# A change to a kernel

A Trainium2 kernel in Tile. Each change is traced through the code before it is run; then its result is given, and at the end why.

## The inputs

From the reference program:

~~~python
D_MODEL = 1024
BATCH = 1
SEQ = 1024
DEPTH = 1
DEC_BATCH = 8
DEC_SEQ = 8
PAST_LEN = 8192
PAGE_SIZE = 128
EPS = 1e-6
POOL_WINDOWS = (2, 4, 8, 16)
N_POOL_GROUPS = len(POOL_WINDOWS)
D_POOL = D_MODEL // 2
POOL_GROUP = D_POOL // N_POOL_GROUPS
POOL_BUF = max(POOL_WINDOWS) - 1
SSM_EXPAND = 2
D_INNER = SSM_EXPAND * D_MODEL
HEAD_DIM = 64
N_HEADS = D_INNER // HEAD_DIM
N_BC_GROUPS = 4
HEADS_PER_GROUP = N_HEADS // N_BC_GROUPS
D_STATE = 128
CONV_W = 4
D_XBC = D_INNER + 2 * N_BC_GROUPS * D_STATE
CHUNK = 128
N_BRANCH = 2
SPLITS = (D_POOL, 2 * D_POOL, 2 * D_POOL + D_INNER, 2 * D_POOL + D_INNER + D_XBC,
          2 * D_POOL + D_INNER + D_XBC + N_HEADS)
IN_COLS = 2 * D_POOL + D_INNER + D_XBC + N_HEADS + N_BRANCH * D_MODEL
kernel_name = "pool_ssd_gated_hybrid_step"
_drawn_inputs = setup_inputs
def setup_inputs(seed: int = 0) -> dict:
    key = jax.random.key(seed)
    ks = jax.random.split(key, 24)
    nrm = lambda k, shape, s: jax.random.normal(k, shape, jnp.float32) * s
    dt0 = jnp.exp(jax.random.uniform(ks[13], (DEPTH, N_HEADS), jnp.float32, np.log(1e-3), np.log(1e-1)))
    return {
        "x_prompt": nrm(ks[0], (BATCH, SEQ, D_MODEL), 1.0),
        "x_sample": nrm(ks[1], (DEC_BATCH, DEC_SEQ, D_MODEL), 1.0),
        "state_pool": nrm(ks[2], (DEPTH, DEC_BATCH, POOL_BUF, D_POOL), 1.0),
        "state_conv": nrm(ks[3], (DEPTH, DEC_BATCH, CONV_W - 1, D_XBC), 1.0),
        "state_ssm": nrm(ks[4], (DEPTH, DEC_BATCH, N_HEADS, HEAD_DIM, D_STATE), 0.5),
        "c_prompt": nrm(ks[5], (BATCH, D_MODEL), 1.0),
        "c_sample": nrm(ks[6], (DEC_BATCH, D_MODEL), 1.0),
        "w_ada": nrm(ks[7], (DEPTH, D_MODEL, 3 * D_MODEL), 0.5 * D_MODEL ** -0.5),
        "b_ada": nrm(ks[8], (DEPTH, 3 * D_MODEL), 0.02),
        "norm_g": 1.0 + nrm(ks[9], (DEPTH, D_MODEL), 0.05),
        "w_in": nrm(ks[10], (DEPTH, D_MODEL, IN_COLS), D_MODEL ** -0.5),
        "conv_w": nrm(ks[11], (DEPTH, CONV_W, D_XBC), CONV_W ** -0.5),
        "conv_b": nrm(ks[12], (DEPTH, D_XBC), 0.02),
        "dt_bias": dt0 + jnp.log(-jnp.expm1(-dt0)),
        "a_log": jnp.log(jax.random.uniform(ks[14], (DEPTH, N_HEADS), jnp.float32, 1.0, 16.0)),
        "d_skip": 1.0 + nrm(ks[15], (DEPTH, N_HEADS), 0.1),
        "ssm_norm_g": 1.0 + nrm(ks[16], (DEPTH, D_INNER), 0.05),
        "pool_w": nrm(ks[17], (DEPTH, N_POOL_GROUPS, POOL_GROUP, POOL_GROUP), POOL_GROUP ** -0.5),
        "pool_scale": 1.0 + nrm(ks[18], (DEPTH, D_POOL), 0.1),
        "w_pool_out": nrm(ks[19], (DEPTH, D_POOL, D_MODEL), D_POOL ** -0.5),
        "w_ssm_out": nrm(ks[20], (DEPTH, D_INNER, D_MODEL), D_INNER ** -0.5),
        "w_o": nrm(ks[21], (DEPTH, D_MODEL, D_MODEL), D_MODEL ** -0.5),
        "final_g": 1.0 + nrm(ks[22], (D_MODEL,), 0.05),
    }
def setup_inputs(seed=0):
    import zlib
    import numpy as np
    out = dict(_drawn_inputs(seed))
    spreads = {}
    factors = {'d_skip': 8.0, 'ssm_norm_g': 7.011, 'pool_scale': 5.987}
    for name, (base, spread) in spreads.items():
        noise = np.random.default_rng([zlib.crc32(name.encode()), seed]).standard_normal(out[name].shape)
        drawn = base * np.exp(spread * noise) if base else spread * noise
        out[name] = __import__('jax').numpy.asarray(drawn.astype(out[name].dtype))
    for name, factor in factors.items():
        out[name] = (out[name] * factor).astype(out[name].dtype)
    return out
~~~

## The kernel

This version passes the check below. Parts that the changes do not touch are left out, as marked.

~~~python
from contextlib import ExitStack
import concourse.bass as bass
import concourse.tile as tile
from concourse import mybir
from concourse.masks import make_identity
from concourse._compat import with_exitstack
F32 = mybir.dt.float32
F32R = mybir.dt.float32r
AF = mybir.ActivationFunctionType
ALU = mybir.AluOpType
PSUM = bass.MemoryType.PSUM
DRAM = bass.MemoryType.DRAM
PRI = 0
# ... lines 14 to 26 stand in the diff
KT = D // P
SEQ = 1024
NB = 8
NS = 64
T = SEQ + NS
DI = 2048
NH = 32
NG = 4
DP = 512
# ... lines 36 to 39 left out
C_UP, C_ZP, C_Z, C_X, C_DT, C_G = 0, 512, 1024, 3072, 6144, 6176
XG = (2, 5, 9)
BLK = tuple((a * 128, min(b * 128, 1088) - a * 128) for a, b in zip((0,) + XG, XG))
GB = ((0, 384), (384, 352), (736, 352))
WINS = (2, 4, 8, 16)
HF, SB = T // 2, T // 4
FAR = 1e30
@with_exitstack
def tile_pool_ssd_step(
    ctx: ExitStack, tc: tile.TileContext,
    x_prompt, x_sample, state_pool, state_conv, state_ssm, c_prompt, c_sample,
    w_ada, b_ada, norm_g, w_in, conv_w, conv_b, dt_bias, a_log, d_skip, ssm_norm_g,
    pool_w, pool_scale, w_pool_out, w_ssm_out, w_o, final_g,
    y_prompt, y_sample, new_pool_p, new_conv_p, new_ssm_p, new_pool_s, new_conv_s, new_ssm_s,
):
    nc = tc.nc
    uid = [0]
    def nm(s):
        uid[0] += 1
        return f"{s}_{uid[0]}"
    cp = ctx.enter_context(tc.tile_pool(name="cp", bufs=1))
    wp = ctx.enter_context(tc.tile_pool(name="wp", bufs=3))
    sm = ctx.enter_context(tc.tile_pool(name="sm", bufs=2))
    dr = ctx.enter_context(tc.tile_pool(name="dr", bufs=1, space=DRAM))
    psA = ctx.enter_context(tc.tile_pool(name="psA", bufs=3, space=PSUM))
    psB = ctx.enter_context(tc.tile_pool(name="psB", bufs=5, space=PSUM))
    kept = []
    def open_(name, bufs, side="left"):
        cm = tc.tile_pool(name=name, bufs=bufs, side=side, reuse_waits="tile")
        kept.append(cm)
        return cm.__enter__()
    def close(n=1):
        for _ in range(n):
            kept.pop().__exit__(None, None, None)
    hp = open_("hp", 8)
    hs = open_("hs", 3)
    pa = open_("pa", 1)
    right = tc.tile_pool(name="tf", bufs=1, side="right", reuse_waits="tile")
    tfp = right.__enter__()
    def G(shape=(P, T), dt=F32):
        return hp.tile(list(shape), dt, tag="G", name=nm("G"), bufs=8)
    def R(shape=(P, T), dt=F32):
        return hs.tile(list(shape), dt, tag="R", name=nm("R"), bufs=3)
    def Y4(pool, dt=F32R):
        return pool.tile([P, 4, T], dt, tag="Y", name=nm("Y"), bufs=2)
    def PB():
        return psB.tile([P, 512], F32, tag="ps", name=nm("ps"))
    def PA():
        return psA.tile([P, 512], F32, tag="mm", name=nm("mm"))
    def const(shape, name, dt=F32):
        return cp.tile(shape, dt, tag=name, name=name)
    load = nc.sync.dma_start
    store_ = nc.scalar.dma_start
    mm = nc.tensor.matmul
    act = nc.scalar.activation
    V = nc.vector
    ident = const([P, P], "ident")
    make_identity(nc, ident)
    blk = const([NS, NB], "blk")
    nc.gpsimd.memset(blk, 1.0)
    nc.gpsimd.affine_select(blk, blk, [[-8, NB]], ALU.is_ge, 0.0, base=0, channel_multiplier=1)
    nc.gpsimd.affine_select(blk, blk, [[8, NB]], ALU.is_ge, 0.0, base=7, channel_multiplier=-1)
    ones = const([P, P], "ones")
    nc.gpsimd.memset(ones, 1.0)
    eps = const([P, 1], "eps")
    nc.gpsimd.memset(eps, EPS)
# ... lines 106 to 108 left out
    c9 = R([NB + 1, D])
    store_(c9[0:1, :], c_prompt)
    store_(c9[1:NB + 1, :], c_sample)
    vb = sm.tile([44, P], F32, tag="stc", name="vb", bufs=4)
    store_(vb[0:16, :], b_ada[0, 0:2048].rearrange("(m p) -> m p", p=P))
    store_(vb[16:24, :], norm_g[0].rearrange("(m p) -> m p", p=P))
    store_(vb[24:40, :], ssm_norm_g[0].rearrange("(m p) -> m p", p=P))
    store_(vb[40:44, :], pool_scale[0].rearrange("(m p) -> m p", p=P))
    act(c9, c9, AF.Silu)
    scT = const([P, KT, 32], "scT")
    nc.gpsimd.memset(scT, 0.0)
    ps = PB()
    for k in range(KT):
        nc.tensor.transpose(ps[:, k * 9:k * 9 + 9], c9[:, k * P:(k + 1) * P], ident[:9, :9])
    V.tensor_copy(scT[:, :, 0:9], ps[:, :72].rearrange("p (k b) -> p k b", b=9))
    vT = const([P, 44], "vT")
    ps = PB()
    nc.tensor.transpose(ps[:, :44], vb, ident[:44, :44])
    V.tensor_copy(vT, ps[:, :44])
    V.tensor_scalar(vT[:, 8:16], vT[:, 8:16], 1.0, None, ALU.add)
    pscl = vT[:, 40:44]
    def split(raw, kept=None, ncols=P):
        hi = wp.tile([P, 4, P], F32R, tag="whi", name=nm("whi"), bufs=4)
        lo = wp.tile([P, 4, P], F32R, tag="wlo", name=nm("wlo"), bufs=4)
        ins = act(hi[:, :, :ncols], raw[:, :, :ncols], AF.Copy)
        if kept is not None:
            kept.append(ins.ins)
        nc.gpsimd.tensor_tensor(lo[:, :, :ncols], raw[:, :, :ncols], hi[:, :, :ncols].bitcast(F32), ALU.subtract)
        return hi, lo
    def raw_(shape=(P, 4, P)):
        return pa.tile(list(shape), F32, tag="raw", name=nm("raw"), bufs=RAW)
    def prep(src, nk):
        out = []
        with tc.high_priority(PRI):
            for k0 in range(0, nk, 4):
                raw = raw_()
                load(raw, src[k0 * P:(k0 + 4) * P, :].rearrange("(k p) c -> p k c", p=P))
                out.append(split(raw))
        return out
    def wcols(c0):
        return lambda: prep(w_in[0, :, c0:c0 + P], KT)
    xr = []
    xbig = [Y4(hs, F32), Y4(hs, F32)]
    ss = const([P, 9], "ss")
    rs = const([P, 9], "rs")
    hh_ = [None] * KT
    hl_ = [None] * KT
    def x_load(i):
        n = P if i < 8 else NS
# ... lines 158 to 278 stand in the diff
    def gemm_(w, rh, rl, nk, done, blocks=GB):
        for o, n in blocks:
            ps = PA()
            for k in range(nk):
                hi, lo = w[k // 4]
                a, b = hi[:, k % 4, :], lo[:, k % 4, :]
                mm(ps[:, :n], a, rh[k][:, o:o + n], start=(k == 0), stop=False)
                mm(ps[:, :n], a, rl[k][:, o:o + n], start=False, stop=False)
                mm(ps[:, :n], b, rh[k][:, o:o + n], start=False, stop=(k == nk - 1))
            with tc.high_priority(PRI):
                done(o, n, ps)
            yield
    dtb = const([P, 2], "dtb")
    Dv = const([P, 16], "Dv")
    cvT = pa.tile([P, 120], F32, tag="cvT", name="cvT")
    def late_loads():
        va = sm.tile([120, P], F32, tag="stc", name="va", bufs=4)
        load(va[0:96, :], conv_w[0].rearrange("k (m p) -> (k m) p", p=P))
        load(va[96:120, :], conv_b[0].rearrange("(m p) -> m p", p=P))
        V.memset(dtb, 0.0)
# ... lines 299 to 304 stand in the diff
        nc.tensor.transpose(ps[:, :120], va, ident[:120, :120])
        nc.tensor.transpose(ps[:, 120:136], dx.rearrange("m h r -> m (h r)"), ident[:16, :16])
        V.tensor_copy(cvT, ps[:, :120])
        V.tensor_copy(Dv, ps[:, 120:136])
    def dram(name, shape, dt=F32):
        return dr.tile(list(shape), dt, tag=name, name=name)
    acs_d, E_d, dts_d = dram("acs_d", [9, NH, P]), dram("E_d", [NH, NS]), dram("dts_d", [P, T])
    yp_d = dram("yp", [P, 4, T])
    gs_d = [dram(f"gs{m}", [P, T]) for m in range(8)]
    gp_d = [dram(f"gp{m}", [P, T]) for m in range(8)]
    m1_d = [dram(f"m1{m}", [P, T]) for m in range(8)]
    z_d = [dram(f"z{g}", [P, 4, T]) for g in range(NG)]
    xbc_d = [dram(f"xbc{g}", [P, 6, T]) for g in range(NG)]
    ys_d = [dram(f"ys{g}", [P, 4, NS]) for g in range(NG)]
    wp_d = [dram(f"wp{m}", [P, 2, 4, P]) for m in range(8)]
    ws_d = [[dram(f"ws{g}{m}", [P, 2, 4, P]) for m in range(8)] for g in range(NG)]
    def behind(engine):
        return tc.issue_after(next(i for i in reversed(nc.cur_bb.bb.instructions) if i.engine == engine))
    def splits():
        jobs = [(w_pool_out[0, :, m * P:(m + 1) * P], None, wp_d[m]) for m in range(8)]
        jobs += [(w_ssm_out[0, g * 512:(g + 1) * 512, m * P:(m + 1) * P], 24 + 4 * g, ws_d[g][m])
                 for g in range(NG) for m in range(8)]
        raws, made = {}, [0]
        def paced():
            return highs[min(made[0] + 3, len(highs) - 1)]
        def begin(n):
            raws[n] = gas[0].tile([P, 4, P], F32, tag="pw", name=nm("pw"), bufs=2)
            with tc.issue_after(paced()):
                store_(raws[n], jobs[n][0].rearrange("(k p) c -> p k c", p=P))
        def halve(n):
            raw, gain = raws[n], jobs[n][1]
            hi = gas[0].tile([P, 4, P], F32R, tag="ph", name=nm("ph"), bufs=1)
            with tc.issue_after(paced()):
                if gain is not None:
                    for k in range(4):
                        act(raw[:, k], raw[:, k], AF.Copy, scale=vT[:, gain + k:gain + k + 1])
                act(hi, raw, AF.Copy)
                store_(jobs[n][2][:, 0], hi.bitcast(F32))
            nc.gpsimd.tensor_tensor(raw.bitcast(F32R), raw, hi.bitcast(F32), ALU.subtract)
        def end(n):
            with behind(mybir.EngineType.SP):
                load(jobs[n][2][:, 1], raws.pop(n))
        at = {}
        for n in range(len(jobs)):
            for f, step in ((end, 5), (begin, 0), (halve, 3)):
                at.setdefault(n * 18 // 5 + step, []).append((f, n))
        for t in range(max(at) + 1):
            made[0] += 1
            for f, n in sorted(at.get(t, ()), key=lambda x: x[1]):
# ... lines 354 to 357 left out
    def ready(d):
        def ws():
            with tc.high_priority(PRI):
                hi, lo = wtiles()
                load(hi.bitcast(F32), d[:, 0])
                load(lo.bitcast(F32), d[:, 1])
            return [(hi, lo)]
        return ws
# ... lines 366 to 371 left out
    def combine():
# ... lines 373 to 377 left out
        def part(lst, k, src, gps=False):
# ... lines 379 to 400 left out
    def pair_w(c0, c1, pri):
        def run():
            with tc.high_priority(pri):
                raws = []
                for j in range(2):
                    r = pa.tile([P, 4, 2, P], F32, tag="rawA", name=nm("rawA"), bufs=3)
# ... lines 407 to 442 left out
    def product(w, A, use):
        for s in range(2):
            turn[0] ^= 1
            p = (PA if turn[0] else PB)()[:, :SB]
            for k in range(4):
                hi, lo = w[0][:, k], w[1][:, k]
# ... lines 449 to 454 left out
    def strassen(w, d0, d1):
        def tmp(tag):
            return pa.tile([P, 2, SB], F32, tag=tag, name=nm(tag))
        def add(x, y):
            return lambda s, p: V.tensor_tensor(y[:, s], x[:, s], p, ALU.add)
        def out(d, o, x, buf, op=ALU.add):
# ... lines 461 to 483 left out
    def pair(c0, c1, f0, f1, pri=PRI):
        def run(w):
            w, prep = w
# ... lines 487 to 519 left out
    def to_dram(func, dst):
        yield
        def done(o, n, comb, buf):
            s = (o % HF) // SB
            comb(buf[:, s])
            act(buf[:, s], buf[:, s], func)
            if s:
                store_(dst[:, o + n - HF:o + n], buf.rearrange("p s n -> p (s n)"))
        yield done
    def dt_w():
        raw = pa.tile([P, KT, NH], F32, tag="rawA", name="dtw", bufs=3)
        load(raw, w_in[0, :, C_DT:C_DT + NH].rearrange("(k p) c -> p k c", p=P))
        return raw
    def dt_unit(w):
# ... lines 534 to 551 left out
    def u_unit(gi):
# ... lines 553 to 559 left out
        us = small([P, NB, 23], "us", 1)
        def done(o, n, comb, buf):
            e = min(o + n, SEQ) - o
            comb(up[:, 15 + o:15 + o + e], 0, e)
            if e < n:
                comb(us[:, :, 15:23], e, n, lambda t: t.rearrange("p (b t) -> p b t", t=8))
        yield done
        V.memset(up[:, 0:15], 0.0)
        ps = PB()
        nc.tensor.transpose(ps[:, :120], stp, ident[:120, :120])
        V.tensor_copy(us[:, :, 0:15], ps[:, :120].rearrange("p (b t) -> p b t", t=15))
        u64 = sm.tile([P, NB, 8], F32, tag="rsm", name=nm("u64"))
        act(u64, us[:, :, 15:23], AF.Copy)
        u15 = sm.tile([P, 27], F32, tag="t27", name=nm("u15"))
        act(u15[:, 0:15], up[:, SEQ:SEQ + 15], AF.Copy)
        yield
        a, av = up, us
        ab = [GA([P, T]) for _ in range(2)]
        for l in range(L):
# ... lines 579 to 581 left out
            bv = small([P, NB, 23], "bv", 2)
# ... lines 583 to 588 left out
        V.scalar_tensor_tensor(d[:, :SEQ], a[:, 15:15 + SEQ], 1.0 / wn, up[:, 15:15 + SEQ], ALU.mult, ALU.subtract)
        e = sm.tile([P, 15], F32, tag="edge", name=nm("edge"), bufs=1)
        V.tensor_tensor(e[:, :wn - 1], a[:, 15:15 + wn - 1], rc[:, :wn - 1], ALU.mult)
        V.tensor_tensor(d[:, :wn - 1], e[:, :wn - 1], up[:, 15:15 + wn - 1], ALU.subtract)
        V.scalar_tensor_tensor(d[:, SEQ:].rearrange("p (b t) -> p b t", t=8), av[:, :, 15:], 1.0 / wn,
                               us[:, :, 15:], ALU.mult, ALU.subtract)
        yield 1
        ps = PB()
# ... lines 597 to 599 left out
        act(o15, ps[:15, :P], AF.Copy)
        act(o64, ps[:NS, P:2 * P], AF.Copy)
        store_(new_pool_p[0, 0, :, gi * P:(gi + 1) * P], o15)
        store_(new_pool_s[0, :, 7:15, gi * P:(gi + 1) * P], o64)
        y = up[:, :T]
        for o, n in BLK:
            ps = PB()
            mm(ps[:, :n], pwt, d[:, o:o + n], start=True, stop=True)
            act(y[:, o:o + n], ps[:, :n], AF.Copy, scale=pscl[:, gi:gi + 1])
        yp_[gi] = y
        yield 1
    def zp_unit(gi):
        yield
        sz = GA([P, T])
        def done(o, n, comb, buf):
            comb(sz[:, o:o + n])
            act(sz[:, o:o + n], sz[:, o:o + n], AF.Silu)
        yield done
        yield
# ... lines 619 to 638 stand in the diff
        yield
        rp = GA([P, CW_])
        seg = rp[:, SEQ + 3:CW_].rearrange("p (b t) -> p b t", t=11)
        V.memset(rp[:, 0:3], 0.0)
        ps = PB()
        nc.tensor.transpose(ps[:, :24], stc, ident[:24, :24])
        act(seg[:, :, 0:3], ps[:, :24].rearrange("p (b t) -> p b t", t=3), AF.Copy)
        def done(o, n, comb, buf):
            e = min(o + n, SEQ) - o
            comb(rp[:, 3 + o:3 + o + e], 0, e)
            if e < n:
                comb(seg[:, :, 3:11], e, n, lambda t: t.rearrange("p (b t) -> p b t", t=8))
        yield done
        t27 = sm.tile([P, 27], F32, tag="t27", name=nm("t27"))
        act(t27[:, 0:24].rearrange("p (s t) -> p s t", t=3),
            rp[:, SEQ:SEQ + 88].rearrange("p (s t) -> p s t", t=11)[:, :, 0:3], AF.Copy)
        act(t27[:, 24:27], rp[:, SEQ + 88:SEQ + 91], AF.Copy)
        n = CW_ - 3
        d = GA([P, CW_])
        act(d[:, :n], rp[:, 0:n], AF.Identity, scale=cvT[:, mc:mc + 1], bias=cvT[:, 96 + mc:97 + mc])
        yield
        for k in range(1, 4):
            V.scalar_tensor_tensor(d[:, :n], rp[:, k:k + n], cvT[:, 24 * k + mc:24 * k + mc + 1], d[:, :n],
                                   ALU.mult, ALU.add)
            if k < 3:
                yield 1
        s64 = sm.tile([P, NB, 8], F32, tag="rsm", name=nm("s64"))
        act(d[:, :SEQ], d[:, :SEQ], AF.Silu)
        act(s64, d[:, SEQ + 3:CW_].rearrange("p (b t) -> p b t", t=11)[:, :, 0:8], AF.Silu)
        store_(dst[:, :SEQ], d[:, :SEQ])
        store_(dst[:, SEQ:], s64.rearrange("p b t -> p (b t)"))
        ps = PB()
        nc.tensor.transpose(ps[:27, :P], t27, ident)
        o27 = sm.tile([27, P], F32, tag="o27", name=nm("o27"))
        act(o27, ps[:27, :P], AF.Copy)
        store_(new_conv_p[0, 0, :, mc * P:(mc + 1) * P], o27[0:3])
        store_(new_conv_s[0, :, :, mc * P:(mc + 1) * P], o27[3:27])
        yield 1
    gate_d = dram("gate_d", [NB + 1, D])
    sel9 = const([P, NB + 1], "sel9")
# ... lines 679 to 681 left out
    def gate_unit(half):
        c = slice(2 * D + half * 512, 2 * D + half * 512 + 512)
        def ws():
            out = []
            for j in range(4):
                w = GA([P, 2, 512])
                load(w, w_ada[0, 2 * j * P:(2 * j + 2) * P, c].rearrange("(k p) c -> p k c", p=P))
                out.append(w)
            return out
        def run(w):
            bg = GA([P, 512])[:NB + 1]
            load(bg, b_ada[0, c].partition_broadcast(NB + 1))
            pg = PB()
            for kk in range(2):
                for r in range(4):
                    k = 4 * kk + r
                    mm(pg[32 * r:32 * r + 32, :], scT[:, k, :], w[k // 2][:, k % 2], start=(kk == 0), stop=(kk == 1))
            gs = pa.tile([P, 512], F32, tag="c2", name=nm("gs"))
# ... lines 700 to 781 left out
        ps = PB()
# ... lines 783 to 830 left out
    def spt(shape, tag, bufs, dt=F32):
        return sp.tile(list(shape), dt, tag=tag, name=nm(tag), bufs=bufs)
    def ssd_samples(g):
# ... lines 834 to 851 left out
        px = PB()
# ... lines 853 to 868 left out
        for hf in range(2):
# ... lines 870 to 872 left out
            px = PB()
# ... lines 874 to 961 left out
    def ckt(shape, tag, bufs=2):
# ... lines 963 to 982 left out
    def chunk(g, c):
# ... lines 984 to 998 left out
        px = PB()
        for q in range(4):
            nc.tensor.transpose(px[:, q * P:(q + 1) * P], xb[:, q], ident)
        pbc = PB()
        nc.tensor.transpose(pbc[:, :P], Bf, ident)
        mm(pbc[:, P:2 * P], Bf, Cf, start=True, stop=True)
        if c > 0:
            act(pbc[:, 2 * P:3 * P], Cf, AF.Copy)
        pxv = px.rearrange("p (h d) -> p h d", d=64)
        heads = slice(8 * g, 8 * g + 8)
        xd = ckt([P, 8, 64], "xd", 2)
        V.tensor_tensor(xd, pxv, dtT[:, c, heads].unsqueeze(2).to_broadcast([P, 8, 64]), ALU.mult)
        xw = ckt([P, 8, 64], "xw", 1)
        V.tensor_tensor(xw, pxv, wdT[:, c, heads].unsqueeze(2).to_broadcast([P, 8, 64]), ALU.mult)
        V.tensor_tensor(dec, dec, pbc[:, P:2 * P].unsqueeze(1).to_broadcast([P, 8, P]), ALU.mult)
        if c > 0:
            V.tensor_tensor(cE, cE, pbc[:, 2 * P:3 * P].unsqueeze(1).to_broadcast([P, 8, P]), ALU.mult)
        bt = ckt([P, P], "bt", 2)
        act(bt, pbc[:, :P], AF.Copy)
        xD = ckt([P, 4, P], "xD")
        for q in range(4):
            act(xD[:, q], xb[:, q], AF.Copy, scale=Dv[:, 4 * g + q:4 * g + q + 1])
        yield
        if c == 0:
            yh[g], yl[g] = [Y4(hs if g % 2 else hp) for _ in range(2)]
        pu = PB()
        mm(pu, bt, xw.rearrange("p h d -> p (h d)"), start=True, stop=True)
        pi = inner(xd, dec, P, *((hst[g], cE) if c > 0 else ()))
        hn = ckt([P, 512], "hst", 2)
        if c == 0:
            act(hn, pu, AF.Copy)
        else:
            nc.gpsimd.tensor_tensor(hn.rearrange("p (h d) -> p h d", d=64), hst[g].rearrange("p (h d) -> p h d", d=64),
                                    Elb[:, c, heads].unsqueeze(2).to_broadcast([P, 8, 64]), ALU.mult)
# ... lines 1033 to 1037 left out
        if c == NC - 1:
            pt = PB()
# ... lines 1040 to 1042 left out
            act(fo, pt.rearrange("p (q n) -> p q n", n=P), AF.Copy)
            store_(new_ssm_p[0, 0, 8 * g:8 * g + 8].rearrange("(q h) p n -> (h p) q n", h=2), fo)
    def p_split():
        ph, pl = Y4(hs), Y4(hs)
        ph_.extend(ph[:, gi] for gi in range(4))
        pl_.extend(pl[:, gi] for gi in range(4))
        for gi in range(4):
            load(pl[:, gi].bitcast(F32), yp_d[:, gi])
        yield
        for gi in range(4):
            act(ph[:, gi], pl[:, gi].bitcast(F32), AF.Copy)
        yield
        for gi in range(4):
            y = pl[:, gi].bitcast(F32)
            (nc.gpsimd if gi % 2 == 0 else V).tensor_tensor(pl[:, gi], y, ph[:, gi].bitcast(F32), ALU.subtract)
# ... lines 1058 to 1073 stand in the diff
        nxt = 0
        done_w = 0
        for i, (pf, run) in enumerate(units):
            if pf is not None:
                while nxt < len(widx) and nxt <= done_w + ahead:
                    pend[widx[nxt]] = units[widx[nxt]][0]()
                    nxt += 1
                done_w += 1
                it = run(pend.pop(i))
                for _ in it or ():
                    if beside is not None:
# ... lines 1085 to 1089 left out
    def plain(f):
        return (None, lambda w: f())
    def weave(main, side):
        out, j = [], 0
        for i, u in enumerate(main):
            out.append(u)
# ... lines 1096 to 1099 left out
    def to_conv():
        nonlocal right
        right.__exit__(None, None, None)
        right = tc.tile_pool(name="ga", bufs=1, side="right", reuse_waits="tile")
        gas.append(right.__enter__())
    def to_ssd():
# ... lines 1106 to 1109 left out
        right_all.append(sd_cm)
        def one(shape, name):
            return sd.tile(shape, F32, tag=name, name=name, bufs=1)
        mask, maskS, blkS = one([P, P], "mask"), one([NS, NB, 8], "maskS"), one([NS, NS], "blkS")
        dtT, acT, wdT = one([P, 9, NH], "dtT"), one([P, 9, NH], "acT"), one([P, 9, NH], "wdT")
        wd3, blk3, Elb = one([96, 2, NH], "wd3"), one([96, 4], "blk3"), one([P, NC, NH], "Elb")
        right = tc.tile_pool(name="sp", bufs=2, side="right", reuse_waits="tile")
        sp = right.__enter__()
        dt_steps.append(dt_end())
        next(dt_steps[0])
# ... lines 1120 to 1129 stand in the diff
    pre = splits()
    units.append(plain(lambda: [None for _ in pre]))
    units.append(plain(to_ssd))
    acc = [None] * 8
    yh, yl = [None] * NG, [None] * NG
    run_units(units, 1, lambda: next(pre, None))
    side = iter([it for g in range(NG) for it in [ssd_samples(g)] * SSTEPS])
    due, made_ = [0.0], [0]
    FIRST = 8
    def samples_beside():
        due[0] += 1
        if due[0] == 7 * LAST - 4:
            with behind(mybir.EngineType.SP):
# ... lines 1143 to 1151 stand in the diff
                next(seq[1])
                first_ws[1] = ready(wp_d[1])()
                next(seq[2])
        if due[0] == 7 * LAST:
            with behind(mybir.EngineType.DVE):
                next(p_in)
        if due[0] <= FIRST:
            next(dt_steps[0], None)
            return
        while made_[0] < (due[0] - FIRST) * 4 * SSTEPS / (7 * LAST - FIRST - SPARE):
# ... lines 1162 to 1164 left out
            next(next(side, iter(())), None)
    SPARE = 7
    def to_chunks():
        nonlocal right, ca
        right.__exit__(None, None, None)
        right = tc.tile_pool(name="ca", bufs=3, side="right", reuse_waits="tile")
        ca = right.__enter__()
        right_all.append(right)
        seq.extend(chunk(g, c) for g in range(NG) for c in range(NC))
        next(seq[0])
    first_ws, first_g = {}, []
# ... lines 1176 to 1178 left out
    for it in side:
        next(it, None)
    if not seq:
        to_chunks()
    for _ in p_in:
# ... lines 1184 to 1186 left out
    right = tc.tile_pool(name="ck", bufs=2, side="right", reuse_waits="tile")
    ck = right.__enter__()
    sq_acc = hs.tile([P, T], F32, tag="sq", name="sq_acc", bufs=1)
    def P_unit(m):
        def run(w):
            if m == 0:
                sg = first_g[0]
            else:
                sg = R()
                with behind(mybir.EngineType.SP):
                    load(sg, gp_d[m])
            def done(o, n, ps):
                V.tensor_tensor(sg[:, o:o + n], ps[:, :n], sg[:, o:o + n], ALU.mult)
            yield from gemm_(w, ph_, pl_, 4, done)
            store_(m1_d[m], sg)
        return (ready(wp_d[m]), run)
    def S_unit(g, m, done):
        def run(w):
            rh = [yh[g][:, q] for q in range(4)]
            rl = [yl[g][:, q] for q in range(4)]
            yield from gemm_(w, rh, rl, 4, done(m))
        return (ready(ws_d[g][m]), run)
    def s_done(m):
        if acc[m] is None:
            acc[m] = G()
            def done(o, n, ps, a=acc[m]):
                act(a[:, o:o + n], ps[:, :n], AF.Copy)
        else:
            def done(o, n, ps, a=acc[m]):
                V.tensor_tensor(a[:, o:o + n], ps[:, :n], a[:, o:o + n], ALU.add)
        return done
    prods = []
    for m in range(8):
        prods.append(P_unit(m))
# ... lines 1221 to 1224 left out
    def pieces():
        ws = first_ws
# ... lines 1227 to 1233 left out
    wo_d = [dram(f"wo{k}", [P, 2, D]) for k in range(8)]
    def wo_splits():
        raws = {}
        for n in range(18):
            if n < 16:
                raws[n] = ck.tile([P, 512], F32, tag="pw", name=nm("pw"), bufs=2)
                load(raws[n], w_o[0, n // 2 * P:n // 2 * P + P, n % 2 * 512:n % 2 * 512 + 512])
            if n > 1:
                load(wo_d[(n - 2) // 2][:, 1, n % 2 * 512:n % 2 * 512 + 512], raws.pop(n - 2))
            yield
            if n < 16:
                hi = ck.tile([P, 512], F32R, tag="ph", name=nm("ph"), bufs=1)
                act(hi, raws[n], AF.Copy)
                store_(wo_d[n // 2][:, 0, n % 2 * 512:n % 2 * 512 + 512], hi.bitcast(F32))
                nc.gpsimd.tensor_tensor(raws[n].bitcast(F32R), raws[n], hi.bitcast(F32), ALU.subtract)
            yield
    wos = wo_splits()
    RATE = 2.56
    FRONT = 4
    def products(t):
        nonlocal made
# ... lines 1255 to 1261 stand in the diff
    for _ in range(FRONT):
        next(pc_)
    next(seq[0])
    for i in range(len(seq)):
        if i > 2:
            next(wos, None)
        if i + 1 < len(seq):
            next(seq[i + 1])
        products(i + 0.4)
        if i > 2:
            next(wos, None)
        next(seq[i], None)
        if i % NC == 3:
            sample_end(i // NC)
        if i + 3 < len(seq):
            next(seq[i + 3])
        if i + 2 < len(seq):
            next(seq[i + 2])
        products(i + 1.0)
# ... lines 1281 to 1287 stand in the diff
    close(1)
    mp = ctx.enter_context(tc.tile_pool(name="mp", bufs=8, side="right", reuse_waits="tile"))
    mq = open_("mq", 5)
    def M(shape=(P, T), dt=F32):
        return mq.tile(list(shape), dt, tag="m", name=nm("m"))
    def M8(shape, dt=F32R):
        return mp.tile(list(shape), dt, tag="m8", name=nm("m8"))
    rs9 = rs
    ps = PB()
    for c in range(9):
        n = min(P, T - c * P)
        mm(ps[:n, c:c + 1], sq_acc[:, c * P:c * P + n], ones[:, 0:1], start=True, stop=True)
    for n, c in ((P, slice(0, 8)), (NS, slice(8, 9))):
        act(rs9[:n, c], ps[:n, c], AF.Sqrt, bias=eps[:n], scale=1.0 / DI)
        V.reciprocal(rs9[:n, c], rs9[:n, c])
    rstd = [PB() for _ in range(3)]
    for c in range(9):
        n = min(P, T - c * P)
        dg = sm.tile([P, P], F32, tag="stc", name=nm("dg"), bufs=4)[:n, :n]
        V.tensor_scalar(dg, ident[:n, :n], rs9[:n, c:c + 1], None, ALU.mult)
        mm(rstd[c // 4][:, c % 4 * P:c % 4 * P + n], ones[:n, :], dg, start=True, stop=True)
    wo, mh, ml = [None] * 8, [None] * 8, [None] * 8
    w4 = [Y4(hp), Y4(hp)]
    pso = [PB(), PB()]
    samples = []
    def wo_prep(k, mem):
        if k < 4:
            hi, lo = w4[0][:, k, :D], w4[1][:, k, :D]
        else:
            hi, lo = mem((P, D), F32R), mem((P, D), F32R)
        load(hi.bitcast(F32), wo_d[k][:, 0])
        load(lo.bitcast(F32), wo_d[k][:, 1])
        wo[k] = (hi, lo)
    def m_split(k, mem):
        sh = sm.tile([P, P], F32R, tag="stc", name=nm("sh"), bufs=4)
        act(sh[:, 0:NS], acc[k][:, SEQ:], AF.Copy)
        V.tensor_tensor(sh[:, NS:P], acc[k][:, SEQ:], sh[:, 0:NS].bitcast(F32), ALU.subtract)
        def sample_mm():
            for part in wo[k]:
                for half in range(2):
                    mm(pso[half], sh, part[:, half * 512:half * 512 + 512],
                       start=(k == 0 and part is wo[k][0]), stop=(k == 7 and part is wo[k][1]))
        samples.append(sample_mm)
        hi, lo = mem((P, SEQ), F32R), mem((P, SEQ), F32R)
        for o, n in (((0, 384), (384, 384), (768, 256)) if k == 7 else ((0, SEQ),)):
            act(hi[:, o:o + n], acc[k][:, o:o + n], AF.Copy)
            V.tensor_tensor(lo[:, o:o + n], acc[k][:, o:o + n], hi[:, o:o + n].bitcast(F32), ALU.subtract)
        mh[k], ml[k] = hi, lo
    def m_done(m):
        r = R()
        load(r, gs_d[m])
        for j, ps in enumerate(rstd):
            s = slice(512 * j, min(512 * j + 512, T))
            V.tensor_tensor(r[:, s], ps[:, :s.stop - s.start], r[:, s], ALU.mult)
# ... lines 1342 to 1344 left out
        def done(o, n, ps):
            s = slice(o, o + n)
            V.tensor_tensor(a[:, s], ps[:, :n], a[:, s], ALU.add)
            if m < 7:
                s = slice(0, T)
                if o + n < T:
                    return
            V.tensor_tensor(a[:, s], a[:, s], r[:, s], ALU.mult)
            (nc.gpsimd if m < 7 else V).tensor_tensor(a[:, s], a[:, s], mt[:, s], ALU.add)
# ... lines 1354 to 1369 left out
    slots = [y[:, q] for y in y4 for q in range(4)]
    def late(shape, dt=F32R):
# ... lines 1372 to 1379 left out
        return wp.tile([P, 512], F32, tag=tag, name=nm("half"), bufs=4)
# ... lines 1381 to 1388 left out
    for half in range(2):
# ... lines 1390 to 1399 left out
        for half in range(2):
# ... lines 1401 to 1405 left out
        for half in range(2):
# ... lines 1407 to 1409 left out
        act(xs_, gsm, AF.Square, accum_out=sso[:, 8:9])
        yield
        ps = PB()
# ... lines 1413 to 1416 left out
        for half in range(2):
            store_(ysr[:, half * 512:half * 512 + 512], gsm[64 * half:64 * half + 64])
    sample = sample_rows()
    for i in range(8):
        if i > 0:
            next(sample, None)
        xt = M((P, D))
# ... lines 1424 to 1429 left out
        rl = sso[:, i:i + 1]
# ... lines 1431 to 1468 left out
def kernel(**inputs):
# ... lines 1470 to 1474 left out
    for name in _INS:
        a = _np.ascontiguousarray(inputs[name])
        arrays[f"in_{name}"] = a
        args.append(nc.dram_tensor(f"in_{name}", a.shape, mybir.dt.from_np(a.dtype), kind="ExternalInput").ap())
    for i, (shape, dtype) in enumerate(_OUTS):
        dt = mybir.dt.from_np(_np.dtype(dtype))
        args.append(nc.dram_tensor(f"out_{i}", shape, dt, kind="ExternalOutput").ap())
# ... lines 1482 to 1485 left out
~~~

## The check

Each version is built for the chip and then run in the instruction-level simulator with its race detector on. The run must end, and the outputs must be finite and agree with the reference within bounds. A version can fail by a data race, a semaphore race, a deadlock, NaN or inf, wrong values, a read of memory that it has not written, or a refusal by the build. The simulator fills memory that was never written with NaN and refuses most reads of bytes that still belong to an earlier tile. Tile gives a tile its slot at its first write; tiles of one tag take their slots in the order in which the code first writes them, while other ready work may be reordered; a deadlock over slots is found when the kernel is built.

## Change 1, to the kernel above

~~~diff
--- before.py
+++ after.py
@@ -14,13 +14,6 @@
 PRIO = 2000
 PW = (1,)
 RAW = 3
-DIR = 1
-LAG = 1
-SQ = (1, 3, 5, 7, 7, 7, 7)
-WK = 7
-XT = {11: (0, 1), 12: (2, 3), 13: (4, 5), 15: (6, 7)}
-PLO = (1, 3, 5, 7)
-TLAG = 2
 TCKW = dict(schedule_with_timeline_sim=True)
 P = 128
 D = 1024
@@ -158,121 +151,87 @@
         xt = R([P, D]) if i == 8 else xbig[i // 4][:, i % 4, :D]
         load(xt[:n], x_prompt[0, i * P:(i + 1) * P, :] if i < 8 else x_sample.rearrange("b t d -> (b t) d"))
         xr.append((xt, n))
-    def x_norm(g3):
-        for i in range((0, *XG)[g3], XG[g3]):
-            xt, n = xr[i]
-            sqj = pa.tile([P, D], F32, tag="rawA", name=nm("sqj"), bufs=3)
-            with (tc.issue_after(h_ins[SQ[i - XG[0]]].ins) if g3 else ExitStack()):
-                act(sqj[:n], xt[:n], AF.Square, accum_out=ss[:n, i:i + 1])
-            act(rs[:n, i:i + 1], ss[:n, i:i + 1], AF.Sqrt, bias=eps[:n], scale=1.0 / D)
-            V.reciprocal(rs[:n, i:i + 1], rs[:n, i:i + 1])
-            V.tensor_scalar(xt[:n], xt[:n], rs[:n, i:i + 1], None, ALU.mult)
+    def x_norm(i):
+        xt, n = xr[i]
+        sqj = pa.tile([P, D], F32, tag="rawA", name=nm("sqj"), bufs=3)
+        act(sqj[:n], xt[:n], AF.Square, accum_out=ss[:n, i:i + 1])
+        act(rs[:n, i:i + 1], ss[:n, i:i + 1], AF.Sqrt, bias=eps[:n], scale=1.0 / D)
+        V.reciprocal(rs[:n, i:i + 1], rs[:n, i:i + 1])
+        V.tensor_scalar(xt[:n], xt[:n], rs[:n, i:i + 1], None, ALU.mult)
+    tf = [None] * KT
     def x_turn(g3, k):
+        if g3 == 0:
+            tf[k] = tfp.tile([P, T], F32, tag="tf", name=nm("tf"), bufs=8)
         px = PB()
         c = 0
         for i in range((0, *XG)[g3], XG[g3]):
             xt, n = xr[i]
             nc.tensor.transpose(px[:, c:c + n], xt[:n, k * P:(k + 1) * P], ident[:n, :n])
             c += n
-        return px
-    for i in range(XG[0]):
-        x_load(i)
-    wraw = {}
+        o = BLK[g3][0]
+        if (k + g3) % 2:
+            act(tf[k][:, o:o + c], px[:, :c], AF.Copy)
+        else:
+            V.tensor_copy(tf[k][:, o:o + c], px[:, :c])
+    pm, wraw = [None] * 2, {}
     wbig = [Y4(hp, F32), Y4(hp, F32)]
-    for k in range(KT):
-        if k == WK:
-            w_first = [wcols(C_G + D)(), prep(w_in[0, 0:512, C_G + D + P:C_G + D + 2 * P], 4)]
-        for half in range(2):
-            wraw[k, half] = wbig[k // 2][:, 2 * k % 4 + half, :D] if k < 4 else G((P, D))
-            load(wraw[k, half], w_ada[0, k * P:(k + 1) * P, half * D:(half + 1) * D])
-    x_norm(0)
-    tf = [None] * KT
-    def x0_turn(k, after=None):
-        with (tc.issue_after(after.ins) if after is not None else ExitStack()):
-            px = x_turn(0, k)
-        w = BLK[0][1]
-        tf[k] = tfp.tile([P, T], F32, tag="tf", name=nm("tf"), bufs=8)
-        if k % 2:
-            act(tf[k][:, :w], px[:, :w], AF.Copy)
-        else:
-            V.tensor_copy(tf[k][:, :w], px[:, :w])
-    for k in range(KT):
-        if all(k not in v for v in XT.values()):
-            x0_turn(k)
-    pm = [PB(), PB()]
-    for k in range(KT):
-        for half in range(2):
-            for j in range(4):
-                a_ins = mm(pm[half][32 * j:32 * j + 32, :256], scT[:, k, :], wraw[k, half][:, j * 256:j * 256 + 256],
-                           start=(k == 0), stop=(k == KT - 1))
-            for kx in XT.get(2 * k + half, ()):
-                x0_turn(kx, a_ins)
-    for i in range(XG[0], XG[1]):
-        x_load(i)
-    w_first[1] += prep(w_in[0, 512:1024, C_G + D + P:C_G + D + 2 * P], 4)
-    for i in range(XG[1], XG[2]):
-        x_load(i)
     md = const([P, 16, 9], "md")
-    for half in range(2):
+    def ada_load(part, k):
+        w = wbig[k // 4][:, k % 4, :D] if part == 0 else G((P, D))
+        wraw[part, k] = w.rearrange("p (s c) -> p s c", s=2)
+        load(wraw[part, k], w_ada[0, k * P:(k + 1) * P, 0:2 * D].rearrange("p (s h c) -> p s h c", s=2, h=2)[:, :, part])
+    def ada_mm(part, k):
+        if k == 0:
+            pm[part] = PB()
+        for j in range(4):
+            mm(pm[part][32 * j:32 * j + 32, :256], scT[:, k, :], wraw[part, k][:, j // 2, j % 2 * 256:j % 2 * 256 + 256],
+               start=(k == 0), stop=(k == KT - 1))
+    def ada_end(part):
         mr = pa.tile([P, 256], F32, tag="rawA", name=nm("mr"), bufs=3)
-        act(mr, pm[half][:, :256], AF.Copy)
+        act(mr, pm[part][:, :256], AF.Copy)
         ps = PB()
         for i in range(2):
             nc.tensor.transpose(ps[:, i * P:(i + 1) * P], mr[:, i * P:(i + 1) * P], ident)
-        m8 = slice(8 * half, 8 * half + 8)
-        V.tensor_tensor(md[:, m8].rearrange("p (j i) b -> p j i b", i=2),
-                        ps[:, :256].rearrange("p (i j b) -> p j i b", i=2, j=4)[:, :, :, 0:9],
-                        vT[:, m8].rearrange("p (j i) -> p j i", i=2).unsqueeze(3).to_broadcast([P, 4, 2, 9]), ALU.add)
-        if half:
-            V.tensor_tensor(md[:, m8], md[:, m8], vT[:, 16:24].unsqueeze(2).to_broadcast([P, 8, 9]), ALU.mult)
-    h_ins = []
+        pv = ps[:, :256].rearrange("p (i j b) -> p j i b", i=2, j=4)
+        for s in (1, 0):
+            m4 = slice(8 * s + 4 * part, 8 * s + 4 * part + 4)
+            V.tensor_tensor(md[:, m4].rearrange("p (j i) b -> p j i b", i=2), pv[:, 2 * s:2 * s + 2, :, 0:9],
+                            vT[:, m4].rearrange("p (j i) -> p j i", i=2).unsqueeze(3).to_broadcast([P, 2, 2, 9]), ALU.add)
+            if s:
+                V.tensor_tensor(md[:, m4], md[:, m4],
+                                vT[:, 16 + 4 * part:20 + 4 * part].unsqueeze(2).to_broadcast([P, 4, 9]), ALU.mult)
     hb = []
-    def hl_tile(k):
-        return hb[1][:, k] if k < 4 else G((P, T), F32R)
-    def h_group(g3):
+    def h_tile(k, j):
+        if not hb:
+            hb.extend(Y4(hp) for _ in range(2))
+        return hb[j][:, k] if k < 4 else G((P, T), F32R)
+    def h_make(g3, k):
         o, w = BLK[g3]
         e = min(o + w, SEQ) - o
-        los = {}
-        def low(k):
-            los[k] = (nc.gpsimd if k in PLO else V).tensor_tensor(
-                hl_[k][:, o:o + w], tf[k][:, o:o + w], hh_[k][:, o:o + w].bitcast(F32), ALU.subtract)
-        for k in range(KT):
-            t = tf[k][:, o:o + w]
-            if g3 == 0:
-                if k == 0:
-                    hb.extend(Y4(hp) for _ in range(2))
-                hh_[k] = hb[0][:, k] if k < 4 else G((P, T), F32R)
-                src = t
-            else:
-                src = x_turn(g3, k)
-            hi = hh_[k][:, o:o + w]
-            sc, sh = md[:, 8 + k], md[:, k]
-            direct = g3 == 0 and k < DIR
-            if direct:
-                ins = act(hi, src[:, :w], AF.Identity, scale=sc[:, 0:1], bias=sh[:, 0:1])
-            with (tc.issue_after(los[k - TLAG].ins) if k - TLAG in los and g3 == 0 else ExitStack()):
-                if g3 and k % 2:
-                    act(t[:, :e], src[:, :e], AF.Identity, scale=sc[:, 0:1], bias=sh[:, 0:1])
-                else:
-                    V.tensor_scalar(t[:, :e], src[:, :e], sc[:, 0:1], sh[:, 0:1], ALU.mult, ALU.add)
-            if e < w:
-                ts_ = t[:, e:w].rearrange("p (b i) -> p b i", i=8)
-                V.tensor_tensor(ts_, src[:, e:w].rearrange("p (b i) -> p b i", i=8),
-                                sc[:, 1:9].unsqueeze(2).to_broadcast([P, NB, 8]), ALU.mult)
-                V.tensor_tensor(ts_, ts_, sh[:, 1:9].unsqueeze(2).to_broadcast([P, NB, 8]), ALU.add)
-            if not direct:
-                ins = act(hi, t, AF.Copy)
-            if g3 == 0:
-                h_ins.append(ins)
-                if k >= LAG:
-                    hl_[k - LAG] = hl_tile(k - LAG)
-                    low(k - LAG)
-            else:
-                low(k)
-        if g3 == 0:
-            for k in range(KT - LAG, KT):
-                hl_[k] = hl_tile(k)
-                low(k)
+        if hh_[k] is None:
+            hh_[k], hl_[k] = h_tile(k, 0), h_tile(k, 1)
+        t = tf[k][:, o:o + w]
+        hi = hh_[k][:, o:o + w]
+        sc, sh = md[:, 8 + k], md[:, k]
+        if e == w:
+            act(hi, t, AF.Identity, scale=sc[:, 0:1], bias=sh[:, 0:1])
+        V.tensor_scalar(t[:, :e], t[:, :e], sc[:, 0:1], sh[:, 0:1], ALU.mult, ALU.add)
+        if e < w:
+            ts_ = t[:, e:w].rearrange("p (b i) -> p b i", i=8)
+            V.tensor_tensor(ts_, ts_, sc[:, 1:9].unsqueeze(2).to_broadcast([P, NB, 8]), ALU.mult)
+            V.tensor_tensor(ts_, ts_, sh[:, 1:9].unsqueeze(2).to_broadcast([P, NB, 8]), ALU.add)
+            act(hi, t, AF.Copy)
+        (nc.gpsimd if k % 2 else V).tensor_tensor(hl_[k][:, o:o + w], t, hi.bitcast(F32), ALU.subtract)
+    line = [0, {}]
+    def in_line(engines, begin=False):
+        traced = nc.cur_bb.bb.instructions
+        for i in traced[len(traced) if begin else line[0]:]:
+            if i.engine in engines:
+                if i.engine in line[1]:
+                    tc.add_manual_dep(i, line[1][i.engine], mybir.DependencyInfo(
+                        mybir.DependencyClass.NoSync, mybir.DependencyReason.DATA), reason="in_line")
+                line[1][i.engine] = i.name
+        line[0] = len(traced)
     def gemm(w, rh, rl, nk, done, blocks=GB):
         for _ in gemm_(w, rh, rl, nk, done, blocks):
             pass
@@ -299,6 +258,7 @@
         load(dtb[0:NH, 0:1], dt_bias[0].rearrange("(h o) -> h o", o=1))
         dk = sm.tile([16, 2], F32, tag="rsm", name="dk")
         load(dk, d_skip[0].rearrange("(m h) -> m h", h=2))
+        yield
         dx = sm.tile([16, 2, 64], F32, tag="stc", name="dx", bufs=4)
         V.tensor_copy(dx, dk.unsqueeze(2).to_broadcast([16, 2, 64]))
         ps = PB()
@@ -619,20 +579,129 @@
         V.tensor_tensor(sz, yp_[gi], sz, ALU.mult)
         store_(yp_d[:, gi], sz)
         yield 1
-    def first_unit(w):
+    def first():
+        ET = mybir.EngineType
+        every = (ET.PE, ET.Activation, ET.DVE, ET.Pool, ET.SP)
+        in_line(every, True)
+        raws = {}
+        def w_load(t, j):
+            raws[t, j] = raw_()
+            c = C_G + D + t * P
+            load(raws[t, j], w_in[0, j * 512:(j + 1) * 512, c:c + P].rearrange("(k p) c -> p k c", p=P))
+        w = {}
+        def w_split(t, j):
+            w[t, j] = split(raws[t, j])
+        banks = {}
+        def products(bi, t, ks):
+            o, n = BLK[bi]
+            if (bi, t) not in banks:
+                banks[bi, t] = (PB if (bi, t) == (1, 1) else PA)()[:, :n]
+            ps = banks[bi, t]
+            for k in ks:
+                hi, lo = w[t, k // 4]
+                a, b = hi[:, k % 4, :], lo[:, k % 4, :]
+                rh, rl = hh_[k][:, o:o + n], hl_[k][:, o:o + n]
+                mm(ps, a, rh, start=(k == 0), stop=False)
+                mm(ps, a, rl, start=False, stop=False)
+                mm(ps, b, rh, start=False, stop=(k == KT - 1))
         tags = iter(("s1", "u2", "u3", "c2", "s1", "u2"))
-        def sink(dst):
-            def done(o, n, ps):
-                buf = pa.tile([P, HF], F32, tag=next(tags), name=nm("g0"))
-                act(buf[:, :n], ps[:, :n], AF.Sigmoid)
-                store_(dst[:, o:o + n], buf[:, :n])
-            return done
-        dn = [sink(gs_d[0]), sink(gs_d[1])]
+        def done(bi, t):
+            o, n = BLK[bi]
+            buf = pa.tile([P, HF], F32, tag=next(tags), name=nm("g0"))
+            act(buf[:, :n], banks[bi, t], AF.Sigmoid)
+            store_(gs_d[t][:, o:o + n], buf[:, :n])
+        for i in range(5):
+            x_load(i)
+        for k in range(KT):
+            ada_load(0, k)
+            if k == KT - 2:
+                w_load(0, 0)
+        w_load(1, 0)
+        for i in range(5, 9):
+            x_load(i)
+        for k in range(6):
+            ada_load(1, k)
+        w_load(0, 1)
+        x_norm(0)
+        x_norm(1)
+        ada_mm(0, 0)
+        ada_mm(0, 1)
+        x_turn(0, 0)
+        x_turn(0, 1)
+        x_norm(2)
+        ada_mm(0, 2)
+        x_turn(0, 2)
+        x_turn(0, 3)
+        x_norm(3)
+        ada_mm(0, 3)
+        x_norm(4)
+        ada_mm(0, 4)
+        x_turn(1, 0)
+        x_turn(1, 1)
+        ada_mm(0, 5)
+        x_turn(1, 2)
+        x_turn(1, 3)
+        ada_mm(0, 6)
+        x_turn(0, 4)
+        x_turn(0, 5)
+        w_split(0, 0)
+        ada_mm(0, 7)
+        ada_end(0)
+        for k in range(2):
+            h_make(0, k)
+        w_split(1, 0)
+        for k in range(2, 4):
+            h_make(0, k)
+        w_load(1, 1)
+        for k in range(6, 8):
+            ada_load(1, k)
+        late = late_loads()
+        next(late)
+        products(0, 0, range(4))
+        x_norm(5)
+        h_make(1, 0)
+        h_make(1, 1)
+        products(0, 1, range(4))
+        ada_mm(1, 0)
+        h_make(1, 2)
+        h_make(1, 3)
+        x_norm(6)
+        products(1, 0, range(4))
+        ada_mm(1, 1)
+        ada_mm(1, 2)
+        x_norm(7)
+        x_norm(8)
+        x_turn(0, 6)
+        x_turn(0, 7)
+        products(1, 1, range(4))
+        ada_mm(1, 3)
+        for k in range(4):
+            x_turn(2, k)
+            h_make(2, k)
+        x_turn(1, 4)
+        x_turn(1, 5)
+        products(2, 0, range(4))
+        ada_mm(1, 4)
+        ada_mm(1, 5)
+        x_turn(1, 6)
+        x_turn(1, 7)
+        w_split(0, 1)
+        x_turn(2, 4)
+        x_turn(2, 5)
+        ada_mm(1, 6)
+        w_split(1, 1)
+        x_turn(2, 6)
+        x_turn(2, 7)
+        ada_mm(1, 7)
+        ada_end(1)
+        next(late, None)
         for bi in range(3):
-            if bi:
-                h_group(bi)
+            for k in range(4, 8):
+                h_make(bi, k)
             for t in range(2):
-                gemm(w[t], hh_, hl_, KT, dn[t], blocks=(BLK[bi],))
+                products(bi, t, range(4 if bi < 2 or t == 0 else 0, 8))
+                done(bi, t)
+        in_line(every)
     def conv_unit(mc, dst):
         stc = sm.tile([24, P], F32, tag="stc", name=nm("stc"), bufs=4)
         load(stc, state_conv[0, :, :, mc * P:(mc + 1) * P].rearrange("b t c -> (b t) c"))
@@ -1058,16 +1127,6 @@
         yield
     ph_, pl_ = [], []
     p_in = p_split()
-    line = [0, None]
-    def in_line(begin=False):
-        traced = nc.cur_bb.bb.instructions
-        for i in traced[len(traced) if begin else line[0]:]:
-            if i.engine == mybir.EngineType.PE:
-                if line[1] is not None:
-                    tc.add_manual_dep(i, line[1], mybir.DependencyInfo(
-                        mybir.DependencyClass.NoSync, mybir.DependencyReason.DATA), reason="in_line")
-                line[1] = i.name
-        line[0] = len(traced)
     def run_units(units, ahead=1, beside=None):
         pend = {}
         widx = [i for i, u in enumerate(units) if u[0] is not None]
@@ -1120,10 +1179,8 @@
     dt_steps = []
     right_all = []
     sd = sp = mask = maskS = blkS = dtT = acT = wdT = wd3 = blk3 = Elb = None
-    h_group(0)
-    x_norm(1)
-    x_norm(2)
-    units = [(lambda: w_first, first_unit), plain(late_loads), (dt_w, dt_unit), plain(combine), plain(to_conv),
+    first()
+    units = [(dt_w, dt_unit), plain(combine), plain(to_conv),
              light[0], gate_unit(0), light[1], gate_unit(1)]
     units.append(plain(lambda: load(new_pool_s[0, :, 0:7, :], state_pool[0, :, 8:15, :])))
     units += weave(heavy, light[2:-LAST])
@@ -1143,9 +1200,9 @@
                 next(p_in)
         if due[0] == 7 * LAST - 3:
             with behind(mybir.EngineType.SP):
-                first_ws[0] = ready(wp_d[0])()
                 first_g.append(R())
                 load(first_g[0], gp_d[0])
+                first_ws[0] = ready(wp_d[0])()
         if due[0] == 7 * LAST - 2:
             next(p_in)
             with behind(mybir.EngineType.SP):
@@ -1255,7 +1312,7 @@
         while made < RATE * t:
             next(pc_, None)
             made += 1
-    in_line(True)
+    in_line((mybir.EngineType.PE,), True)
     with behind(mybir.EngineType.Activation):
         for i in (0, 1):
             next(seq[i])
@@ -1281,7 +1338,7 @@
     for it in (pc_, wos):
         for _ in it:
             pass
-    in_line()
+    in_line((mybir.EngineType.PE,))
     right.__exit__(None, None, None)
     while right_all:
         right_all.pop().__exit__(None, None, None)
~~~

### Trace

1. The hunks in order.
 - Constants `DIR`, `LAG`, `SQ`, `WK`, `XT`, `PLO`, `TLAG` go.
 - `x_norm` takes one `i`. `x_turn` now allocates `tf[k]` (tag "tf", 8 slots) and copies out of a `PB()` bank.
 - `w_ada` is loaded by halves: `ada_load`, `ada_mm`, `ada_end` use `wbig` (tag "Y"), eight `G` tiles, `pm[part]`, `mr` and `md`.
 - `h_tile` and `h_make` replace `h_group`. `in_line` moves and takes a set of engines.
 - `late_loads` gains a `yield` before `dx`.
 - `first()` replaces `first_unit`; it uses tags "raw", "whi", "wlo", "mm", "ps", "s1", "u2", "u3", "c2", and chains five engines.
 - The units list loses two entries. The SP loads near `first_ws[0]` change order. The two later `in_line` calls name PE.

2. Are the blocks consistent? `XG = (2, 5, 9)` gives `BLK` = (0,256), (256,384), (640,448). `x_turn(0,k)` transposes tiles 0 and 1 (256 columns), `x_turn(1,k)` tiles 2 to 4 (384), `x_turn(2,k)` tiles 5 to 7 plus 64 rows of tile 8 (448). All fit a 512-column bank. `x_norm(2)`, `x_norm(3)` and `x_norm(4)` precede `x_turn(1,0)`; `x_norm(5)` to `x_norm(8)` precede `x_turn(2,0)`. Each `x_turn(0,k)` precedes the other turns of that `k`, so `tf[k]` exists.

3. Does the ada split index correctly? The DRAM view is "p (s h c)" with c=512, and `[:, :, part]` takes columns part\*512 and 1024+part\*512, giving [128,2,512]. In `ada_mm`, j=3 reads `[:, 1, 256:512]` and writes PSUM partitions 96 to 127. `ada_end` transposes; `pv` splits 256 columns into i=2, j=4, b=32. For s=1, part=1, `m4` is 12:16 and `pv[:, 2:4]` supplies j=2,3 with i=0,1, hence md 12 to 15. The gains are `vT[:, 20:24]`. These match the old meaning of `md`: shift in 0:8, scale in 8:16.

4. Does one group's start flag erase another's in `pm`? Four groups share the bank but sit in four 32-partition quadrants. The Trainium skill's page "PSUM — Partial Sum Buffer" states that a first matmul clears bits only in the bank and quadrants it writes. The groups do not touch each other.

5. Is every h operand written before the products? `h_make(0,0..3)` follows `ada_end(0)`, which fills md 0:4 and 8:12, exactly what k=0..3 reads. k=4..7 are made after `ada_end(1)`. For block 1 (e == w), `hi` reads `t` through Identity before the in-place `tensor_scalar`; it is a reader of `t` traced first. For block 2, e = 1024-640 = 384, w = 448, and the 64 sample columns are handled through `ts_`. Nothing is missing.

6. SBUF slots under the forced order. "Y" in `hp` has 2 slots: `wbig` holds both until `ada_mm(0,7)`; `hb` is first written in `h_make(0,0)`, later on every engine concerned. "G" has 8: `ada_load(1,0..7)` takes all, read by `ada_mm(1,0..7)`; the `hh_`/`hl_` tiles for k=4..7 (8 tiles) come after `ada_mm(1,7)`. "raw" has `RAW = 3`: (0,0), (1,0), (0,1); the fourth, (1,1), is loaded after `w_split(0,0)` in the trace, and that split waits on nothing behind this load. "whi" and "wlo" have 4 each for four splits. These admit progress.

7. PSUM slots. The pools are `psA` with `bufs=3` and `psB` with `bufs=5`, and `PA()` passes no override: `psA.tile([P, 512], F32, tag="mm", ...)`. `products` opens banks by
`banks[bi, t] = (PB if (bi, t) == (1, 1) else PA)()[:, :n]`.
 The calls in `first()` run as follows:
 - `products(0, 0, range(4))`: PA, first "mm" slot.
 - `products(0, 1, range(4))`: PA, second slot.
 - `products(1, 0, range(4))`: PA, third slot.
 - `products(1, 1, range(4))`: PB.
 - `products(2, 0, range(4))`: PA, a fourth "mm" tile.
 Question: is any of the first three released by then? Their only reader is `done`, in `act(buf[:, :n], banks[bi, t], AF.Sigmoid)`, called only in the last loop. Before that reader each bank also needs its matmuls for k=4..7 from that loop, `products(bi, t, range(4 if bi < 2 or t == 0 else 0, 8))`. No `done` stands earlier, so all three slots are live when (2,0) first writes.

8. Could the scheduler bring the later work forward? Without a forced order it could finish (0,0) first, once k=4..7 exists. The end of `first()` is `in_line(every)`, with `every` containing `ET.PE`. It walks all instructions traced since `in_line(every, True)` and gives each the predecessor `line[1][i.engine]` on its engine. So on PE the first matmul of (2,0) must be placed before the k=4 matmul of (0,0). It must also precede `ada_mm(1,4)` to `ada_mm(1,7)`, on which `ada_end(1)` and thus h for k=4..7 depend.

9. The cycle, closed. The first matmul of (2,0) needs an "mm" slot. A slot needs `done(0,0)` (or (0,1) or (1,0)). `done(0,0)` needs the k=4..7 matmuls of (0,0). Those follow the (2,0) matmul in the PE chain. No printed line breaks it, and the omitted lines cannot shorten it: the whole of `first()`, `PA`, both PSUM pools and `in_line` are printed. Borrowing an idle "ps" bank is not possible, since the tag and pool fix the slot set, and 3+5 banks already take all eight.

10. Does the other PSUM tag hold? While (1,1) and `pm[1]` are live, "ps" has three free slots for `x_turn(2,k)`, whose copies go to ACT or DVE immediately after. It would advance; only "mm" stops.

11. The remaining places. `late_loads` is now a generator, advanced once for its loads and once after `ada_end(1)`, so `cvT` and `Dv` are written before the units. The `first_ws[0]`/`first_g` swap only changes load order. `gs_d[t]` is written in three disjoint column ranges, 0:256, 256:640 and 640:1088, each from a `buf` of at least 448 columns (HF=544). The six `tags` cover six `done` calls. Whether omitted lines use a removed constant cannot be told.

12. Weighing. Indices, `md` layout and SBUF slots hold. The fourth "mm" tile under a PE order that puts it before its predecessors' completion is a circular wait on every schedule. It should be met while the schedule is built, before any value is computed. The forecast is a slot deadlock reported at build.

Verdict before the run: it deadlocks (chance of passing: 4 in 100).

### Result

The version deadlocked.

~~~text
DeadlockException: Deadlock detected!
Tile mm_70_586 (needed by I-587, InstMatmult from kernel.py::604) is waiting for a slot of tag 'mm' of pool 'psA' (bufs=3); all of that tag's slots are held by mm_51_421, mm_53_445, mm_56_474.
If the tiles on a line above must be live at the same time, raise bufs= for their tag or give some of them another tag.
  line 1539, in kernel: with tile.TileContext(nc, **TCKW) as tc:
~~~

## Trying a fix

Steps 7 to 9 found this fault. `mm_51_421`, `mm_53_445` and `mm_56_474` are the banks of (0,0), (0,1) and (1,0); `mm_70_586` is (2,0)'s, refused at bufs=3. Its bank should come from "ps", where step 10 counts three free slots.

~~~diff
--- before.py
+++ after.py
@@ -596,5 +596,5 @@
             o, n = BLK[bi]
             if (bi, t) not in banks:
-                banks[bi, t] = (PB if (bi, t) == (1, 1) else PA)()[:, :n]
+                banks[bi, t] = (PB if (bi, t) in ((1, 1), (2, 0)) else PA)()[:, :n]
             ps = banks[bi, t]
             for k in ks:
~~~

Three "mm" banks now stay open, and (2,1) takes one only after earlier `done` calls. In "ps", `pm[1]`, (1,1), (2,0) and one turning bank make four of five; the banks of `ada_end(1)` and `late_loads` come after `pm[1]`'s last read. Every slot wait then points backward in the chained order. A fault hidden later, or an omitted use of a removed name, remains the risk; a pass is likely. Chance of passing: 88 in 100.

The patched version passed the check.

The run confirms that the patched version builds, ends and agrees with the reference; it was not run on a chip. The patch cures the fault: (2,0) draws its bank from `PB`, with no order added and the early half-products kept. It gives up one free "ps" slot, so the `x_turn` calls traced after (2,0) opens have two instead of three.

## Why change 1 failed

A tile can take a slot only when every user of an earlier tile in that slot can be placed before its first write. The slot count stands in `psA`'s `bufs=3`, and the order is forced by `in_line(every)`; the message reports the tag, its three holders and the tile refused, and the chain is read from the code. Before the change, `gemm` finished a bank over all `KT` steps and called `done` before the next bank was opened, so in traced order no "mm" bank was left half-filled while the next was opened.

On a chip. The build stops while the instructions are being ordered, so no program exists and nothing reaches a chip.

The trace in hindsight. Steps 7 to 9 decided it, and they hold. The failing run settles that the schedule could not bring `done(0, 0)` forward past the chain. Steps 3, 5, 6, 10 and 11, on the `md` layout, the h tiles, the "Y", "G" and "raw" slots, the spare "ps" banks and the split `late_loads`, could not be tested by a build that stopped; the patched version, which shares those lines, supports them. Step 6 is loose on "Y": the first `wbig` tile is last read at `ada_mm(0, 3)`, which only frees its slot sooner. Step 10's three free "ps" slots become two once (2,0) opens there, and the pass shows that two admit progress. Step 11 left open whether omitted lines use a removed constant; the patched version was built and run without a missing name.

To carry over. When a change forces an order on the engines, count for each tile's first write the earlier tiles of its tag whose last use cannot be placed before that write. They must be fewer than the tag's `bufs`.
